# A change to a kernel

A Trainium2 kernel in raw Bass. Each change is traced through the code before it is run; then its result is given, and at the end why.

## The inputs

From the reference program:

~~~python
D_MODEL = 1024
BATCH = 1
SEQ = 256
DEPTH = 2
DEC_BATCH = 8
DEC_SEQ = 8
PAST_LEN = 2048
PAGE_SIZE = 128
N_EVEN = (DEPTH + 1) // 2
N_ODD = DEPTH // 2
RET_HEADS = 4
RET_DK = D_MODEL // 8
RET_DV = D_MODEL // 8
ML_HEADS = 4
ML_DK = D_MODEL // 8
ML_DV = D_MODEL // 8
ML_CONV = 4
HG_HEADS = 8
HG_DK = D_MODEL // 8
HG_DV = D_MODEL // 8
D_FF = 2816
N_EXPERTS = 8
TOP_K = 2
D_FF_EXPERT = 2816
RET_CHUNK = 128
ML_CHUNK = 128
HG_CHUNK = 16
ROPE_BASE = 10000.0
EPS = 1e-6
FORGET_BIAS_LO = 3.0
FORGET_BIAS_HI = 6.0
RET_W = RET_HEADS * RET_DV
ML_W = ML_HEADS * ML_DV
HG_W = HG_HEADS * HG_DV
AB_SPLITS = (RET_HEADS * RET_DK, RET_HEADS * RET_DK, RET_W, RET_W,
             ML_HEADS * ML_DK, ML_HEADS * ML_DK, ML_W, ML_W, ML_HEADS, ML_HEADS)
AB_IN = sum(AB_SPLITS)
C_SPLITS = (HG_HEADS * HG_DK, HG_HEADS * HG_DK, HG_W, HG_W)
C_IN = sum(C_SPLITS)
kernel_name = 'hybrid_retnet_mlstm_hgrn2_moe_step'
~~~

The reference program's inputs, by name, type and shape:

~~~text
x_prompt: float32 [1, 256, 1024]
x_sample: float32 [8, 8, 1024]
state_ret: float32 [1, 8, 4, 128, 128]
state_mlstm_c: float32 [1, 8, 4, 128, 128]
state_mlstm_n: float32 [1, 8, 4, 128]
state_mlstm_m: float32 [1, 8, 4]
state_conv: float32 [1, 8, 3, 1024]
state_hgrn: float32 [1, 8, 8, 128, 128]
ln_mix: float32 [2, 1024]
ln_ffn: float32 [2, 1024]
ln_final: float32 [1024]
w_in_ab: float32 [1, 1024, 4104]
b_gates_ab: float32 [1, 8]
conv_w_ab: float32 [1, 4, 1024]
conv_b_ab: float32 [1, 1024]
ret_gn: float32 [1, 512]
ml_gn: float32 [1, 512]
w_out_ab: float32 [1, 1024, 1024]
w_in_c: float32 [1, 1024, 4096]
hg_lower: float32 [2, 1024]
hg_gn: float32 [1, 1024]
w_out_c: float32 [1, 1024, 1024]
w_ffn_gate: float32 [1, 1024, 2816]
w_ffn_up: float32 [1, 1024, 2816]
w_ffn_down: float32 [1, 2816, 1024]
w_router: float32 [1, 1024, 8]
b_router: float32 [1, 8]
w_moe_gate: float32 [1, 8, 1024, 2816]
w_moe_up: float32 [1, 8, 1024, 2816]
w_moe_down: float32 [1, 8, 2816, 1024]
~~~

## The kernel

This version passes the check below. Parts that the changes do not touch are left out, as marked.

~~~python
import math
from contextlib import ExitStack
import numpy as np
import concourse.bass as bass
from concourse import mybir
F32 = mybir.dt.float32
I32 = mybir.dt.int32
F32R = mybir.dt.float32r
ALU = mybir.AluOpType
ACT = mybir.ActivationFunctionType
AX = mybir.AxisListType
P = 128
D = 1024
KD = D // P
# ... lines 15 to 149 left out
def trunk_kernel(nc, A, O):
    with ExitStack() as ctx:
# ... lines 152 to 154 left out
        def S(name):
            if name not in sems:
                sems[name] = ctx.enter_context(nc.semaphore(name))
            return sems[name]
# ... lines 159 to 194 left out
        Q = region(0, KD, NT)
        K = region(2560, KD, NT)
# ... lines 197 to 214 left out
        LV = [[region(18176 + (2 * s + i) * 4 * NT, 4, NT) for i in range(2)] for s in range(2)]
# ... lines 216 to 367 left out
        def halves(X, j):
            m = 1 << j
            if j >= 3:
                w = X[:, :, 0:TP]
                if j == 7:
                    return w[:, :, 0:P], w[:, :, P:TP], w[:, :, P - 1:P]
                w = w.rearrange("p h (n m) -> p h n m", m=2 * m)
                return w[:, :, :, 0:m], w[:, :, :, m:2 * m], w[:, :, :, m - 1:m]
            w = X.rearrange("p h (n m) -> p (h n) m", m=2 * m)
            return w[:, :, 0:m], w[:, :, m:2 * m], w[:, :, m - 1:m]
        block = ctx.enter_context(nc.Block())
        @block.tensor
        def _(pe):
# ... lines 381 to 553 left out
            def scores(u):
                b = open_bank("dve")
                mm(b[:, 0:TP], K[:, u, 0:P], Q[:, u, 0:TP], start=True, stop=True)
                mm(b[:, TP:TP + P], K[:, u, P:TP], Q[:, u, P:TP], start=True, stop=True)
                ins = mm(b[0:SMP, 384:448], K[:, u, TP:NT], Q[:, u, TP:NT], start=True, stop=True)
                close_bank("dve", ins, ("sc", 0, u))
            def turn_keys(layer, u):
                b = open_bank("act")
                for i, (t0, tn) in enumerate(BLK):
                    ins = nc.tensor.transpose(b[0:tn, i * P:(i + 1) * P], K[:, u, t0:t0 + tn], ident)
# ... lines 564 to 699 left out
                elif name == "center":
                    center(u)
                elif name == "var":
                    head_variances("hn0", u)
                elif name == "mix":
                    head_scale("hn0", u)
                elif name == "conv_out":
                    conv_rows()
                elif name == "n_out":
                    pe.wait_ge(S("n_out"), 1)
                    b = open_bank("act")
                    ins = nc.tensor.transpose(b[0:36, 0:P], NOUT, ident)
                    close_bank("act", ins, "n_out")
            head_variances("hn0", 1)
            def projection_out(kind, src, heads):
                out = {"oab": "mix0_h", "oc": "mix1_h"}[kind]
                w = need_unit(kind, 0, 0)
                b = [open_bank("dve", j) for j in range(2)]
                for k in range(KD):
                    if k == HEADS[1][0]:
                        for u in HEADS[1]:
                            head_scale(heads, u)
                    pe.wait_ge(S(out), k + 1)
                    for j in range(2):
                        ins = product3(b[j][:, 0:NT], [x[:, k, j * P:(j + 1) * P] for x in w], [x[:, k, :] for x in src],
                                       k == 0, k == KD - 1)
                        if k == KD - 1:
                            close_bank("dve", ins, (kind, j))
                used_unit((kind, 0, 0), "dve", (kind, 1))
                for k in range(2, KD):
                    if k % 2 == 0:
                        w = need_unit(kind, k // 4, k % 4 // 2)
                    gemm_tile(w, k % 2 * P, src, "dve", (kind, k), KD)
                    if k % 2:
                        used_unit((kind, k // 4, k % 4 // 2), "dve", (kind, k))
            part.update(act="tail_act", dve="tail_dve")
            projection_out("oab", HA, "hn0")
            HF = (HH_F, HL_F)
            for f in range(FT):
                key = ("ffn", f // 2, f % 2)
                w = need_unit(*key)
                gemm_tile(w, 0, HF, "dve", ("fg", f), KD, "n1_h" if f == 0 else None)
                if f == 0:
                    mean_squares("n1")
                gemm_tile(w, P, HF, "dve", ("fu", f), KD)
                used_unit(key, "dve", ("fu", f))
            for m in range(KD):
                b = open_bank("dve")
                for half in range(2):
                    w = need_unit("fd", m, half)
                    for q in range(FT // 2):
                        k = FT // 2 * half + q
                        if m == 0:
                            pe.wait_ge(S("ff_ready"), k + 1)
                        ins = product3(b[:, 0:NT], [x[:, q, :] for x in w], [x[:, k, :] for x in (FTH, FTL)],
                                       k == 0, k == FT - 1)
                    if half == 0:
                        ins.then_inc(S("fd_half_used"), 1)
                        unit_read[place[("fd", m, 0)]] = (S("fd_half_used"), m + 1)
                close_bank("dve", ins, ("fd", m))
                used_unit(("fd", m, 1), "dve", ("fd", m))
            HC = (HH, HL_C)
            def same_scores(s):
                pe.wait_ge(S("hgrn_k"), 4 * s + 4)
                if s == 0:
                    pe.wait_ge(S("q_silu"), 4)
                else:
                    pe.wait_ge(S("q_silu"), 5)
                for h in range(4 * s, 4 * s + 4, 2):
                    b = open_bank("dve")
                    for j in range(2):
                        for i in range(2):
                            at = slice(i * P, (i + 1) * P)
                            ins = mm(b[:, (2 * j + i) * P:(2 * j + i + 1) * P], K[:, h + j, at], Q[:, h + j, at],
                                     start=True, stop=True)
                    close_bank("dve", ins, ("diag", h))
                b = open_bank("dve")
                for h in range(4):
                    ins = mm(b[0:SMP, h * SMP:(h + 1) * SMP], K[:, 4 * s + h, TP:NT], Q[:, 4 * s + h, TP:NT],
                             start=True, stop=True)
                close_bank("dve", ins, ("diag", s, "s"))
# ... lines 781 to 786 stand in the diff
                        ins = mm(b[:, h * P:(h + 1) * P], L[:, h, 0:P], L[:, h, P:TP], start=True, stop=True)
                    close_bank("dve", ins, ("lv", s, j))
                    return
                for h in range(0, 4, 2):
                    b = open_bank("dve")
                    for q in range(2):
                        for i in range(2):
                            at = slice(i * P, (i + 1) * P)
                            ins = mm(b[:, (2 * q + i) * P:(2 * q + i + 1) * P], L[:, h + q, at], L[:, h + q, at],
                                     start=True, stop=True)
                    close_bank("dve", ins, ("lv", s, j, h) if h == 0 or j < 3 else ("lv", s, j))
                if j < 3:
                    b = open_bank("dve")
                    for h in range(4):
                        ins = mm(b[0:SMP, h * SMP:(h + 1) * SMP], L[:, h, TP:NT], L[:, h, TP:NT], start=True, stop=True)
                    close_bank("dve", ins, ("lv", s, j))
            part.update(tile="tail_dve")
            for n, (name, u) in enumerate(C_STEPS):
                if name in C_GROUP:
                    key = ("c", C_GROUP[name] + u // 4, u % 4 // 2)
                    tile = tile_parts(need_unit(*key), u % 2 * P, HC, "tile", ("c", name, u), KD,
                                      "n2_h" if (name, u) == ("f", 0) else None)
                    def tile_done(key=key, name=("c", name, u)):
                        if name[2] % 2:
                            used_unit(key, "dve", name)
                    if with_next(C_STEPS, n, ("out",)):
                        open_tile.append((tile, tile_done))
                    else:
                        for _ in tile:
                            pass
                        tile_done()
                elif name == "varc":
                    head_variances("hn1", u)
                elif name == "mixc":
                    head_scale("hn1", u)
                elif name == "ms":
                    mean_squares("n2")
                elif name == "rt":
                    token_roots("n2")
                elif name == "v":
                    key = ("c", 4 + u // 6, u // 3 % 2)
                    token_block(need_unit(*key), HC, key, ("V", 1, u // 6), u % 3)
                elif name in ("la", "lb"):
                    if u == 0:
                        same_scores("ab".index(name[1]))
                    else:
                        level_scores("ab".index(name[1]), 8 - u)
                elif name == "turn":
                    pe.wait_ge(S("hgrn_kend"), u // 4 + 1)
                    turn_keys(1, u)
                elif name == "out":
                    after_empty(pe, (("V", 1, u // 4), u % 4 // 2, 2))
                    piece_along(outputs(1, u, PH[:, u, :], lambda: after_empty(pe, ("lv", u // 4, 0)), Q[:, u, TP:NT]))
                elif name == "state":
                    after_empty(pe, (("V", 1, u // 4), u % 4 // 2, 2))
                    state_prompt(1, u)
                    piece_along(state_samples(1, u))
            head_variances("hn1", 1)
            projection_out("oc", (HH, HL_O), "hn1")
            pe.wait_ge(S("router_in"), 32)
            b = open_bank("dve")
            for k in range(KD):
                if k == 4:
                    mean_squares("n3")
                pe.wait_ge(S("n3_value"), k + 1)
                ins = mm(b[0:NE, 0:NT], wrt[:, k, :], U_R[:, k, :], start=(k == 0), stop=(k == KD - 1))
                if k < CREDIT:
                    ins.then_inc(S("unit_used"), 1)
            close_bank("dve", ins, "logit_rows")
            token_roots("n3")
            pe.wait_ge(S("logits_ready"), 1)
            b = open_bank("dve")
            for i, (t0, tn) in enumerate(BLK):
                ins = nc.tensor.transpose(b[0:tn, i * NE:(i + 1) * NE], LGT[:, t0:t0 + tn], ident[0:NE, 0:NE])
            close_bank("dve", ins, "logits")
            for i, (t0, tn) in enumerate(BLK):
                for g in range(2):
                    b = open_bank("act")
                    for k in range(4):
                        ins = nc.tensor.transpose(b[0:tn, k * P:(k + 1) * P], U_R[:, 4 * g + k, t0:t0 + tn], ident)
# ... lines 867 to 903 left out
            def expert_round(it, last):
# ... lines 905 to 921 left out
                def turn(c):
# ... lines 923 to 942 left out
                for p, (kind, c, q) in enumerate(UNITS):
# ... lines 944 to 960 left out
                    if p in after_turn:
                        turn(after_turn[p])
# ... lines 963 to 1068 left out
        def _(act):
# ... lines 1070 to 1140 left out
            def conv_silu(k):
                act.wait_ge(S("conv_sum"), k + 1)
                dst = (Q if k < 4 else K)[:, H4 + k % 4, :]
# ... lines 1144 to 1223 left out
            for name, u in AB_STEPS:
                if name in ("rq", "rk"):
                    split_dense()
                    for h in range(4):
                        if h == 3:
                            split_dense()
                        free(fn((Q, K)[GROUP[name]][:, h, :], take(("ab", GROUP[name], h))[:, 0:NT], ACT.Copy))
# ... lines 1231 to 1303 left out
            def level_exps(s, j):
                act.wait_ge(S(f"level_diff{s}"), 8 - j)
                L = LV[s][j % 2]
                cols = slice(0, TP) if j >= 3 else slice(0, NT)
                fn(L[:, :, cols], L[:, :, cols], ACT.Exp).then_inc(S(f"level_exp{s}"), 1)
            for name, u in C_STEPS:
                if name in ("f", "q") and u < 4:
                    after_empty(act, ("c", name, u))
                    if name == "f":
                        fn(K[:, u, :], K[:, u, :], ACT.Sigmoid).then_inc(S("f_sigmoid"), 1)
                    else:
                        fn(Q[:, u, :], Q[:, u, :], ACT.Silu).then_inc(S("q_silu"), 1)
# ... lines 1316 to 1321 left out
                elif name == "sig":
                    after_empty(act, ("c", "f", 7))
                    fn(K[:, 4:8, :], K[:, 4:8, :], ACT.Sigmoid).then_inc(S("f_sigmoid"), 1)
                elif name == "ln":
                    act.wait_ge(S("hgrn_k"), 4 * u + 4)
                    fn(LV[u][1][:, :, :], LV[u][1][:, :, :], ACT.Ln).then_inc(S("forget_ln"), 1)
                elif name == "silu":
                    after_empty(act, ("c", "q", 7))
                    fn(Q[:, 4:8, :], Q[:, 4:8, :], ACT.Silu).then_inc(S("q_silu"), 1)
# ... lines 1331 to 1336 left out
                elif name == "xend":
                    act.wait_ge(S("end_diff"), u + 1)
                    at = slice(4 * u, 4 * u + 4)
                    fn(LV[u][1][:, :, :], LV[u][1][:, :, :], ACT.Exp).then_inc(S("end_exp"), 1)
                    fn(ES[:, at, :], CUM[:, at, TP:NT], ACT.Exp).then_inc(S("end_exp"), 1)
                elif name == "turn":
# ... lines 1343 to 1444 left out
        def _(dve):
# ... lines 1446 to 1557 left out
            def rope(r):
                X4 = (Q, K)[r][:, 0:H4, :]
# ... lines 1560 to 1589 left out
            def ret_score(u):
                v.tensor_tensor(QE[:, u % 2, :], Q[:, u, TP:NT], qdec[:, u, :], ALU.mult).then_inc(S("qe0"), 1)
# ... lines 1592 to 1596 left out
            def mlstm_score(u):
# ... lines 1598 to 1600 left out
                v.tensor_tensor(QE[:, u % 2, :], Q[:, u, TP:NT], WPS[:, u % 2, :], ALU.mult).then_inc(S("qe0"), 1)
# ... lines 1602 to 1708 left out
                        if tag == "hn1":
                            dve.wait_ge(S("gated1"), u + 1)
                        else:
                            after_empty(dve, ("cen", u))
                        scaled_head(src, tag, u)
                    low(out, u, src, lo)
            def projected_out(kind, tag, row, dst, lo=None, hi=None):
                for k in range(KD):
                    add_to_x((kind, k), k)
                    after_empty(dve, (kind, k))
                    gained(tag, row, k, dst)
                    if k > 0 and lo is not None:
                        low(tag, k - 1, dst, lo, hi)
                    if k > 1:
                        add_squares(tag, k - 1)
                    if k % 2:
                        split_dense()
                if lo is not None:
                    low(tag, KD - 1, dst, lo, hi)
                    add_squares(tag, KD - 1)
                scale_of(tag)
            bound = prm[:, PRM["hg_lower"]:PRM["hg_lower"] + 16].rearrange("p (a b) -> p a b", b=8)
            step(v.tensor_tensor(LBT[:, 2, :], bound[:, 0, :], bound[:, 1, :], ALU.max))
            v.tensor_tensor(LBT[:, 0, :], bound[:, 0, :], LBT[:, 2, :], ALU.subtract)
            v.tensor_tensor(LBT[:, 1, :], bound[:, 1, :], LBT[:, 2, :], ALU.subtract).then_inc(S("lb_max"), 1)
            mix(OR, "hn0", "mix0", HL_A)
            dve.wait_ge(S("lb_exp"), 1)
            step(v.tensor_tensor(LBT[:, 2, :], LBT[:, 0, :], LBT[:, 1, :], ALU.add))
            step(v.reciprocal(LBT[:, 2, :], LBT[:, 2, :]))
            step(v.tensor_tensor(LB, LBT[:, 1, :], LBT[:, 2, :], ALU.mult))
            step(v.tensor_scalar(OMLB, LB, -1.0, 1.0, ALU.mult, ALU.add))
            dve.wait_ge(S("stores"), 16 * 6)
            projected_out("oab", "n1", 0, U_F, HL_F, HH_F)
            for f in range(FT + 1):
                if f < FT:
                    b = take(("fg", f))
                    free(v.tensor_tensor(SG[:, f % NSG, :], b[:, 0:NT], rsq[:, :], ALU.mult))
                if f == FT // 2:
                    v.memset(PH[SMP:P, :, 384:448], 0.0)
                    for i in range(NST):
                        dve.wait_ge(S(f"state_out_{i}"), 16 * len(range(i, KD, NST)))
                if f > 0:
                    dve.wait_ge(S("ff_hi"), f)
                    v.tensor_tensor(FTL[:, f - 1, :], SG[:, (f - 1) % NSG, :], FTH[:, f - 1, :].bitcast(F32),
                                    ALU.subtract).then_inc(S("ff_ready"), 1)
                if f < FT:
                    split_dense()
                    b = take(("fu", f))
                    dve.wait_ge(S("ff_silu"), f + 1)
                    free(v.tensor_tensor(SG[:, f % NSG, :], SG[:, f % NSG, :], b[:, 0:NT], ALU.mult))
            for k in range(KD):
                split_dense()
                b = take(("fd", k))
                free(v.tensor_tensor(SG[:, k % NSG, :], b[:, 0:NT], rsq[:, :], ALU.mult))
                after_empty(dve, ("fd", k))
                v.tensor_tensor(xT[:, k, :], xT[:, k, :], SG[:, k % NSG, :], ALU.add).then_inc(S("fd_added"), 1)
                dve.wait_ge(S("fd_added"), k + 1)
                gained("n2", 8, k, U_C)
                if k > 0:
                    low("n2", k - 1, U_C, HL_C)
                if k > 1:
                    add_squares("n2", k - 1)
                split_dense()
            low("n2", KD - 1, U_C, HL_C)
            add_squares("n2", KD - 1)
            scale_of("n2")
            def forget(h):
                s, i = h // 4, h % 4
                dve.wait_ge(S("f_sigmoid"), h + 1 if s == 0 else 5)
                v.tensor_scalar(LV[s][1][:, i, :], K[:, h, :], OMLB[:, h:h + 1], LB[:, h:h + 1], ALU.mult,
                                ALU.add).then_inc(S("forget"), 1)
                dve.wait_ge(S("forget"), h + 1)
                v.tensor_scalar(K[:, h, :], LV[s][1][:, i, :], -1.0, 1.0, ALU.mult, ALU.add).then_inc(S("hgrn_k"), 1)
            def of_half(X, s, j):
                return halves(X[:, 4 * s:4 * s + 4, :], j)
            def level_differences(s, j):
                ls, lt, _ = halves(LV[s][j % 2], j)
                cs, ct, ref = of_half(CUM, s, j)
                v.tensor_tensor(lt, ct, ref.to_broadcast(list(ct.shape)), ALU.subtract)
                v.tensor_tensor(ls, ref.to_broadcast(list(cs.shape)), cs, ALU.subtract).then_inc(S(f"level_diff{s}"), 1)
# ... lines 1789 to 1796 stand in the diff
                    b = take(("lv", s, j))
                    free(v.tensor_copy(PH[:, 4 * s:4 * s + 4, P:TP], b[:, :].rearrange("p (h n) -> p h n", n=P)))
                    return
                after_empty(dve, ("lv", s, j + 1) if j < 6 else ("diag", s, "s"))
                mask = level[:, j, :].bitcast(mybir.dt.uint32).unsqueeze(1).to_broadcast([P, 2, P])
                for h in range(0, 4, 2):
                    b = take(("lv", s, j, h) if h == 0 or j < 3 else ("lv", s, j))
                    for q in range(2):
                        both = PH[:, 4 * s + h + q, 0:384].rearrange("p (i n) -> p i n", n=P)[:, 0:3:2, :]
                        ins = v.copy_predicated(both, mask, b[:, 2 * q * P:2 * (q + 1) * P].rearrange("p (i n) -> p i n", n=P))
                    free(ins)
                if j < 3:
                    b = take(("lv", s, j))
                    mask = level[0:SMP, j, 0:SMP].bitcast(mybir.dt.uint32).unsqueeze(1).to_broadcast([SMP, 4, SMP])
                    free(v.copy_predicated(PH[0:SMP, 4 * s:4 * s + 4, 384:448], mask,
                                           b[0:SMP, 0:4 * SMP].rearrange("p (h n) -> p h n", n=SMP)))
            def same_scores(s):
                for h in range(4 * s, 4 * s + 4, 2):
                    b = take(("diag", h))
                    for q in range(2):
                        both = PH[:, h + q, 0:384].rearrange("p (i n) -> p i n", n=P)[:, 0:3:2, :]
                        ins = v.tensor_tensor(both, b[:, 2 * q * P:2 * (q + 1) * P].rearrange("p (i n) -> p i n", n=P),
                                              ident.unsqueeze(1).to_broadcast([P, 2, P]), ALU.mult)
                    free(ins)
                b = take(("diag", s, "s"))
                free(v.tensor_tensor(PH[0:SMP, 4 * s:4 * s + 4, 384:448],
                                     b[0:SMP, 0:4 * SMP].rearrange("p (h n) -> p h n", n=SMP),
                                     ident[0:SMP, 0:SMP].unsqueeze(1).to_broadcast([SMP, 4, SMP]), ALU.mult))
            for name, u in C_STEPS:
                if name in C_GROUP:
                    b = take(("c", name, u))
                    if name == "g" and u < 4:
                        after_fill(dve, ("lv", 0, 0))
                    dst = {"f": K, "q": Q, "g": GC}[name]
                    free(v.tensor_tensor(dst[:, u, :], b[:, 0:NT], rsq[:, :], ALU.mult))
                elif name == "wl":
                    split_dense()
                elif name == "v":
                    after_empty(dve, ("n2", "rt"))
                    c, half, i = u // 6, u // 3 % 2, u % 3
                    tn, at = BLK[i][1], 512 * c + 256 * half
                    b = take((("V", 1, c), half, i))
                    free(v.tensor_scalar(V[0:tn, i, at:at + 256], b[0:tn, 0:256], RTOK[0:tn, i:i + 1], None, ALU.mult))
                elif name == "forget":
                    forget(u)
                elif name == "scan":
                    if u == 0:
                        pad_values()
                    dve.wait_ge(S("forget_ln"), u + 1)
                    for h in range(4):
                        ins = v.tensor_tensor_scan(CUM[:, 4 * u + h, :], C("reset"), LV[u][1][:, h, :], 0.0, ALU.mult, ALU.add)
                    step(ins)
                    level_differences(u, 7)
                elif name in ("pa", "pb"):
                    s = "ab".index(name[1])
                    dve.wait_ge(S("q_silu"), 4 + s)
                    level_products(s, 7 - u)
                elif name in ("da", "db"):
                    s = "ab".index(name[1])
                    if u > 1:
                        after_fill(dve, ("lv", s, 9 - u))
                    level_differences(s, 7 - u)
                elif name in ("la", "lb"):
                    s = "ab".index(name[1])
                    if u == 0:
                        same_scores(s)
                    else:
                        level_scores(s, 8 - u)
                elif name == "end":
                    at = slice(4 * u, 4 * u + 4)
                    end = LV[u][1]
                    after_fill(dve, ("lv", u, 1))
                    v.tensor_tensor(end[:, :, 0:TP], CUM[:, at, TP - 1:TP].to_broadcast([P, 4, TP]), CUM[:, at, 0:TP],
                                    ALU.subtract)
                    cs = CUM[:, at, TP:NT].rearrange("p h (b t) -> p h b t", t=TS)
                    v.tensor_tensor(end[:, :, TP:NT].rearrange("p h (b t) -> p h b t", t=TS),
                                    cs[:, :, :, TS - 1:TS].to_broadcast([P, 4, NB, TS]), cs,
                                    ALU.subtract).then_inc(S("end_diff"), 1)
# ... lines 1875 to 1880 stand in the diff
                    dec = ES[:, u, :].rearrange("p (b t) -> p b t", t=TS)[:, :, TS - 1]
                    new_states(1, u, lambda q: dec[:, q:q + 1])
                elif name == "rootc":
                    head_reciprocals("hn1", u)
                elif name == "mixc":
                    dve.wait_ge(S("gated1"), u + 1)
                    scaled_head(OH, "hn1", u)
                elif name == "gate":
                    dve.wait_ge(S("hn1_squares"), u + 1)
                    dve.wait_ge(S("g_silu"), u // 4 + 1)
                    v.scalar_tensor_tensor(out=OH[:, u, :], in0=OH[:, u, :], scalar=prow("hg_gn", u), in1=GC[:, u, :],
                                           op0=ALU.mult, op1=ALU.mult).then_inc(S("gated1"), 1)
            after_fill(dve, ("lv", 1, 0))
            mix(OH, "hn1", "mix1", HL_O)
            v.memset(HN[SMP:P, 2, :], 0.0)
            v.memset(ONE[SMP:P, 2, :], 0.0)
            projected_out("oc", "n3", 8, U_R)
            b = take("logit_rows")
            dve.wait_ge(S("router_in"), 32)
            free(v.tensor_tensor(LGT, b[0:NE, 0:NT], rsq[0:NE, :], ALU.mult))
            after_empty(dve, "logit_rows")
            v.tensor_scalar(LGT, LGT, brt[:, 0:1], None, ALU.add).then_inc(S("logits_ready"), 1)
            step(v.memset(LG[:, :, :], 0.0))
            b = take("logits")
            v.tensor_copy(LG[:, 0:2, :], b[:, 0:16].rearrange("p (i e) -> p i e", e=NE))
            free(v.tensor_copy(LG[0:SMP, 2, :], b[0:SMP, 16:24]))
            after_empty(dve, "logits")
            c1 = CMP[:, :, :].rearrange("p i (e f) -> p (i e) f", f=NE)
            c2 = CM2[:, :, :].rearrange("p i (e f) -> p (i e) f", f=NE)
            for i in range(3):
                other = LG[:, i, :].unsqueeze(1).to_broadcast([P, NE, NE])
                me = LG[:, i, :].unsqueeze(2).to_broadcast([P, NE, NE])
                v.tensor_tensor(c1[:, i * NE:(i + 1) * NE, :], other, me, ALU.is_gt)
                v.tensor_tensor(c2[:, i * NE:(i + 1) * NE, :], other, me, ALU.is_equal)
            v.reduce_max(V1[:, :], LG[:, :, :], AX.X)
            step(v.memset(RND[:, :], 0.0))
            step(v.tensor_tensor(CM2[:, :, :], CM2[:, :, :], C("tie").unsqueeze(1).to_broadcast([P, 3, 64]), ALU.mult))
            step(v.tensor_tensor(CMP[:, :, :], CMP[:, :, :], CM2[:, :, :], ALU.add))
            step(v.tensor_reduce(SELM[:, :, :].rearrange("p i e -> p (i e)"), c1, AX.X, ALU.add))
            v.tensor_scalar(SELM[:, :, :], SELM[:, :, :], 1.5, None, ALU.is_lt).then_inc(S("chosen"), 1)
            v.tensor_tensor(GATE[:, :, :], LG[:, :, :], V1[:, :].unsqueeze(2).to_broadcast([P, 3, NE]),
                            ALU.subtract).then_inc(S("router_diff"), 1)
            step(v.memset(RANK[:, :, :], 0.0))
            b = take("ranks")
            v.tensor_copy(RANK[:, 0:2, :], b[:, 0:2 * NE].rearrange("p (i e) -> p i e", e=NE))
            v.tensor_copy(RANK[0:SMP, 2, :], b[0:SMP, 2 * NE:3 * NE])
            free(v.reduce_max(RND[:, 0:1], b[:, 24:32], AX.X))
            after_empty(dve, "ranks")
            for i, (t0, tn) in enumerate(BLK):
                v.tensor_scalar(ONE[0:tn, i, :], C("slot", tn), RANK[0:tn, i, 0:1], SELM[0:tn, i, 0:1], ALU.is_equal,
                                ALU.mult).then_inc(S("first_slots"), 1)
            over = float((NE - 1) * CAP)
            v.tensor_scalar(ROW1[:, :, :], RANK[:, :, :], CAP - 0.5, over, ALU.is_gt, ALU.mult)
            v.tensor_scalar(ROW2[:, :, :], RANK[:, :, :], 2 * CAP - 0.5, over, ALU.is_gt, ALU.mult)
            base = C("rowbase").rearrange("p (i e) -> p i e", e=NE)
            dve.wait_ge(S("first_slots"), 3)
            step(v.tensor_tensor(RANK[:, :, :], RANK[:, :, :], base, ALU.add))
            step(v.tensor_tensor(ROW1[:, :, :], ROW1[:, :, :], ROW2[:, :, :], ALU.add))
            step(v.scalar_tensor_tensor(out=RANK[:, :, :], in0=RANK[:, :, :], scalar=1.0, in1=ROW1[:, :, :], op0=ALU.add,
                                        op1=ALU.add))
            dve.wait_ge(S("chosen"), 1)
            step(v.tensor_tensor(RANK[:, :, :], RANK[:, :, :], SELM[:, :, :], ALU.mult))
            v.reduce_max(ROW_OF[:, 0, :], RANK[:, :, :], AX.X)
            step(v.tensor_reduce(ROW_OF[:, 1, :], RANK[:, :, :], AX.X, ALU.add))
            step(v.tensor_tensor(ROW_OF[:, 1, :], ROW_OF[:, 1, :], ROW_OF[:, 0, :], ALU.subtract))
            v.tensor_scalar(IDX[:, :, :], ROW_OF[:, :, :], CAP - 1.0, None, ALU.add).then_inc(S("rows_known"), 1)
            v.tensor_scalar(RND[:, 1:2], RND[:, 0:1], CAP + 0.5, 8.0, ALU.is_gt, ALU.mult).then_inc(S("y_free"), 1)
            step(v.tensor_scalar(RND[:, 2:3], RND[:, 0:1], 2 * CAP + 0.5, 8.0, ALU.is_gt, ALU.mult))
            step(v.tensor_tensor(RND[:, 3:4], RND[:, 1:2], RND[:, 2:3], ALU.add))
            step(v.tensor_scalar(NIT[0:1, 1:2], RND[0:1, 3:4], float(NE - 1), None, ALU.add))
            v.tensor_scalar(NIT[0:1, 0:1], RND[0:1, 3:4], float(NE), None, ALU.add).then_inc(S("rounds_known"), 1)
            def split_low(hi, p):
                s, w = STAGE_OF[p], SLOT_OF[p]
                dve.wait_ge(S("unit_hi"), hi)
                n = unit_size(p)
                v.tensor_tensor(WL[w][:, 0:n], STAGE[:, s, 0:n], WH[w][:, 0:n].bitcast(F32), ALU.subtract).then_inc(
                    S("unit_split"), 1)
            def tokens_low(k, g, first):
                dve.wait_ge(S("xg_high"), k + g + 1)
                hi, lo = [X[:, 4 * g:4 * g + 4, :].rearrange("p k n -> p (k n)") for X in (XGH, XGL)]
# ... lines 1961 to 2038 left out
                step(v.reciprocal(SS[0:tn, i:i + 1], SS[0:tn, i:i + 1]))
                v.scalar_tensor_tensor(out=YN[0:tn, i, :], in0=XA[0:tn, i, :], scalar=SS[0:tn, i:i + 1], in1=GAIN[0:tn],
                                       op0=ALU.mult, op1=ALU.mult).then_inc(S("y_rows"), 1)
            for i, (t0, tn) in enumerate(BLK):
                dve.wait_ge(S("x_rows"), i + 1)
                dve.wait_ge(S("half_sum"), i + 4)
                for g in range(2):
                    at = slice(g * 512, (g + 1) * 512)
                    ins = v.tensor_tensor(XA[0:tn, i, at], XA[0:tn, i, at], banks[(0, 2, 6)[i] + g][0:tn, :], ALU.add)
                ins.then_inc(S("sum_rows"), 1)
                if i == 0:
                    dve.wait_ge(S("gain_in"), 16)
                else:
                    scaled(i - 1, P)
            scaled(2, SMP)
        @block.gpsimd
        def _(pool):
            g = nc.gpsimd
            g.memset(XC[:, :, 0:3], 0.0).then_inc(S("history_zero"), 1)
            g.memset(ZERO[:, :], 0.0).then_inc(S("zero"), 1)
            g.memset(WGH[:, :, :].bitcast(F32), 0.0).then_inc(S("zero"), 1)
            g.memset(WGL[:, :, :].bitcast(F32), 0.0).then_inc(S("zero"), 1)
            def src_of(layer, u):
                if layer:
                    return A["state_hgrn"][0, :, u]
                return A["state_ret"][0, :, u] if u < H4 else A["state_mlstm_c"][0, :, u - H4]
            def dst_of(layer, u):
                if layer:
                    return O["hg_s"][0, :, u]
                return O["ret_s"][0, :, u] if u < H4 else O["mc_s"][0, :, u - H4]
            def load_state(layer, u):
                pool.dma_start(ST[:, u % NST], src_of(layer, u).rearrange("b k v -> k b v")).then_inc(
                    S(f"state_in_{layer}_{u % NST}"), 16)
            def store_state(layer, u):
                after_empty(pool, ("ss", layer, u, 1))
                pool.dma_start(dst_of(layer, u).rearrange("b k v -> k b v"), ST[:, u % NST]).then_inc(
                    S(f"state_out_{u % NST}"), 16)
            def spread(layer, u):
                if u >= 1:
                    after_fill(pool, ("ss", layer, u - 1, 1))
                v1 = V[0:SMP, 2, u * DH:(u + 1) * DH].unsqueeze(1).to_broadcast([SMP, NB // 2, DH])
                m = C("hmask", SMP).unsqueeze(2).to_broadcast([SMP, NB // 2, DH])
                g.tensor_tensor(VX[0:SMP], v1, m, ALU.mult).then_inc(S(f"vx{layer}"), 1)
            pool.dma_start(gbias[:, :], A["b_gates_ab"][0].rearrange("(r h) -> h r", r=2),
                          allow_slow_non_contiguous=True).then_inc(S("rows_in"), 16)
            pool.dma_start(mrow[:, :], A["state_mlstm_m"][0].rearrange("b h -> h b"),
                          allow_slow_non_contiguous=True).then_inc(S("rows_in"), 16)
            pool.dma_start(wrt[:, :, :], A["w_router"][0].rearrange("(k p) e -> p k e", p=P)).then_inc(S("router_in"), 16)
            pool.dma_start(brt[:, :], A["b_router"].rearrange("o e -> e o"),
                          allow_slow_non_contiguous=True).then_inc(S("router_in"), 16)
            pool.wait_ge(S("dense_split"), 5)
            for u in range(NST):
                load_state(0, u)
            stored = [0] * NST
            def conv_tail(k):
                after_empty(pool, ("ab", 4 + k // 4, k % 4))
                g.tensor_copy(CT[:, k, 0:3], XC[:, k % 4, TP:SX])
                tail = XC[:, k % 4, SX:XW].rearrange("p (b t) -> p b t", t=3 + TS)[:, :, TS:TS + 3]
                g.tensor_copy(CT[:, k, 3:27].rearrange("p (b t) -> p b t", t=3), tail).then_inc(S("conv_tail"), 1)
            pool.wait_ge(S("history_zero"), 1)
            for name, u in AB_STEPS:
                if name in ("mq", "mk"):
                    conv_tail(4 * (GROUP[name] - 4) + u)
                elif name == "silu" and u >= 4:
                    pool.wait_ge(S("conv_silu"), u + 1)
                    g.tensor_scalar(K[:, u, :], K[:, u, :], DH ** -0.5, None, ALU.mult).then_inc(S("keys_scaled"), 1)
                elif name == "weigh":
                    if u == 0:
                        pool.wait_ge(S("rope_done"), 2)
                        after_empty(pool, (("V", 0, 0), 2))
                    if u >= H4:
                        after_empty(pool, (("V", 0, 1), (u - H4) // 2, 2))
                    spread(0, u)
                elif name == "state":
                    if 1 <= u <= KD - NST:
                        pool.wait_ge(S(f"state_out_{(u - 1) % NST}"), 16 * stored[(u - 1) % NST])
                        load_state(0, u - 1 + NST)
                    store_state(0, u)
                    stored[u % NST] += 1
            after_fill(pool, ("fd", KD - 1))
# ... lines 2119 to 2126 stand in the diff
                elif name == "state":
                    if 1 <= u <= KD - NST:
                        pool.wait_ge(S(f"state_out_{(u - 1) % NST}"), 16 * stored[(u - 1) % NST])
                        load_state(1, u - 1 + NST)
                    store_state(1, u)
                    stored[u % NST] += 1
            pool.wait_ge(S("rows_written"), 16 * NZERO)
            pool.wait_ge(S("rows_known"), 1)
            for i, (t0, tn) in enumerate(BLK):
                after_empty(pool, ("hn", i, 1))
                for j in range(2):
                    row = bass.IndirectOffsetOnAxis(ap=IDX[0:tn, j, i:i + 1], axis=0)
                    g.indirect_dma_start(XD[:, :], row, HN[0:tn, i, :], None).then_inc(S("rows_sent"), 16)
            def fetch(j, dst, name):
                for i, (t0, tn) in enumerate(BLK):
                    row = bass.IndirectOffsetOnAxis(ap=IDX[0:tn, j, i:i + 1], axis=0)
                    g.indirect_dma_start(dst[0:tn, i, :], None, XD[:, :], row).then_inc(S(f"{name}_in_{i}"), 16)
            pool.wait_ge(S("second_written"), 16)
            fetch(1, Y2, "second")
            pool.wait_ge(S("gain_in"), 16)
            fetch(0, Y1, "first")
            for s in range(NST):
                pool.wait_ge(S(f"state_out_{s}"), 16 * stored[s])
_IN = ["x_prompt", "x_sample", "state_ret", "state_mlstm_c", "state_mlstm_n", "state_mlstm_m", "state_conv",
       "state_hgrn", "ln_mix", "ln_ffn", "ln_final", "w_in_ab", "b_gates_ab", "conv_w_ab", "conv_b_ab", "ret_gn",
       "ml_gn", "w_out_ab", "w_in_c", "hg_lower", "hg_gn", "w_out_c", "w_ffn_gate", "w_ffn_up", "w_ffn_down",
       "w_router", "b_router", "w_moe_gate", "w_moe_up", "w_moe_down"]
_OUT = [("y_prompt", (1, TP, D)), ("y_sample", (NB, TS, D)),
        ("ret_p", (1, 1, 4, DH, DH)), ("ret_s", (1, NB, 4, DH, DH)),
        ("mc_p", (1, 1, 4, DH, DH)), ("mc_s", (1, NB, 4, DH, DH)),
        ("mn_p", (1, 1, 4, DH)), ("mn_s", (1, NB, 4, DH)),
        ("mm_p", (1, 1, 4)), ("mm_s", (1, NB, 4)),
        ("conv_p", (1, 1, 3, D)), ("conv_s", (1, NB, 3, D)),
        ("hg_p", (1, 1, HG, DH, DH)), ("hg_s", (1, NB, HG, DH, DH))]
def kernel(**inputs):
    import concourse.bacc as bacc
    from concourse.bass_utils import run_bass_kernel_spmd
    nc = bacc.Bacc("TRN2", target_bir_lowering=False, num_devices=1)
    arrays = {f"in_{name}": np.ascontiguousarray(inputs[name]) for name in _IN}
    arrays["in_cst"] = constants()
    ins = {name[3:]: nc.dram_tensor(name, a.shape, F32, kind="ExternalInput").ap() for name, a in arrays.items()}
    outs = {name: nc.dram_tensor(f"out_{name}", shape, F32, kind="ExternalOutput").ap() for name, shape in _OUT}
    trunk_kernel(nc, ins, outs)
    r = run_bass_kernel_spmd(nc, [arrays], core_ids=[0])
    return tuple(r.results[0][f"out_{name}"] for name, _ in _OUT)
~~~

## The check

Each version is built for the chip and then run in the instruction-level simulator with its race detector on. The run must end, and the outputs must be finite and agree with the reference within bounds. A version can fail by a data race, a semaphore race, a deadlock, NaN or inf, wrong values, a read of memory that it has not written, or a refusal by the build. The simulator fills memory that was never written with NaN and refuses most reads of bytes that still belong to an earlier tile.

## Change 1, to the kernel above

~~~diff
--- before.py
+++ after.py
@@ -781,6 +781,8 @@
             def level_scores(s, j):
                 L = LV[s][j % 2]
                 pe.wait_ge(S(f"level_mul{s}"), 8 - j)
+                if s == 0:
+                    pe.wait_ge(S("level_keys"), 8 - j)
                 if j == 7:
                     b = open_bank("dve")
                     for h in range(4):
@@ -1789,8 +1791,10 @@
             def level_products(s, j):
                 ls, lt, _ = halves(LV[s][j % 2], j)
                 dve.wait_ge(S(f"level_exp{s}"), 8 - j)
-                v.tensor_tensor(lt, lt, of_half(Q, s, j)[1], ALU.mult)
-                v.tensor_tensor(ls, ls, of_half(K, s, j)[0], ALU.mult).then_inc(S(f"level_mul{s}"), 1)
+                ins = v.tensor_tensor(lt, lt, of_half(Q, s, j)[1], ALU.mult)
+                if s == 1:
+                    ins = v.tensor_tensor(ls, ls, of_half(K, s, j)[0], ALU.mult)
+                ins.then_inc(S(f"level_mul{s}"), 1)
             level = C("level").rearrange("p (j n) -> p j n", n=P)
             def level_scores(s, j):
                 if j == 7:
@@ -1875,6 +1879,8 @@
                 elif name == "kend":
                     at = slice(4 * u, 4 * u + 4)
                     dve.wait_ge(S("end_exp"), 2 * u + 2)
+                    if u == 0:
+                        dve.wait_ge(S("level_keys"), KD)
                     v.tensor_tensor(K[:, at, :], K[:, at, :], LV[u][1][:, :, :], ALU.mult).then_inc(S("hgrn_kend"), 1)
                     v.tensor_tensor(Q[:, at, TP:NT], Q[:, at, TP:NT], ES[:, at, :], ALU.mult).then_inc(S("qe1"), 1)
                 elif name == "state":
@@ -2119,8 +2125,16 @@
             for u in range(NST):
                 pool.wait_ge(S(f"state_out_{u}"), 16 * stored[u])
                 load_state(1, u)
+            def key_product(j):
+                ls = halves(LV[0][j % 2], j)[0]
+                pool.wait_ge(S("level_exp0"), 8 - j)
+                g.tensor_tensor(ls, ls, halves(K[:, 0:4, :], j)[0], ALU.mult).then_inc(S("level_keys"), 1)
             for name, u in C_STEPS:
-                if name == "turn":
+                if name == "pa":
+                    if u == 0:
+                        pool.wait_ge(S("hgrn_k"), 4)
+                    key_product(7 - u)
+                elif name == "turn":
                     if u % 2 == 0:
                         after_empty(pool, (("V", 1, u // 4), u % 4 // 2, 2))
                     spread(1, u)
~~~

### Trace

1. The hunks in order.
 - PE `level_scores`: for `s == 0` adds `pe.wait_ge(S("level_keys"), 8 - j)`.
 - DVE `level_products`: for `s == 0` the `ls` multiply by K disappears, and `level_mul0` now rides on the `lt` multiply.
 - DVE `kend`, `u == 0`: adds a wait for `level_keys >= KD`, which is 8.
 - Pool: new `key_product(j)` multiplies the `ls` half of `LV[0][j % 2]` by K heads 0-3, incrementing `level_keys` by 1.
 - Pool's `C_STEPS` loop gains a "pa" arm, with `hgrn_k >= 4` at `u == 0`.

2. PE wait counts. Pool runs `key_product(7 - u)`. Trip u=0 is j=7, which makes `level_keys` 1; u=4 is j=3, making it 5; u=7 is j=0, making it 8. PE waits for 8 - j: 1 at j=7, 5 at j=3, 8 at j=0. The "la" arm calls `level_scores(s, 8 - u)`, with u=0 reserved for `same_scores`, so the levels match. Only Pool increments `level_keys`, one instruction per level. The Trainium skill says that a Pool instruction's completion requires all eight cores, with writes landed, so a count of n means n whole products.

3. Does `level_mul0` still mean what PE needs? It now covers `lt` alone, once per level, in DVE order. PE needs both halves of L: `L[:, h, 0:P]` and `L[:, h, P:TP]` at j=7, mixed blocks below. The second wait supplies the other half. For `s == 1`, `ins` is rebound to the `ls` multiply, so `level_mul1` rides on the last instruction as before. `lt` for s=1 precedes it on the same queue, the arrangement of the old code with the same attachment point.

4. Do DVE and Pool touch the same bytes while both run? At j=7 `halves` gives columns 0:128 to Pool and 128:256 to DVE. At j=3 the blocks are 16 columns, with 0:8 for `ls` and 8:16 for `lt`. At j=0 they are alternate columns over all NT. The halves are disjoint at every level. The third item, `ref`, comes from CUM in `level_differences`, not from LV. K and Q are only read here. A shared SBUF port can delay one engine, but changes no data.

5. Is the input of the Pool multiply ready? `pool.wait_ge(S("level_exp0"), 8 - j)` follows the ACT instruction `fn(L[:, :, cols], ..., ACT.Exp).then_inc(S(f"level_exp{s}"), 1)`. That one covers 0:TP for j>=3 and 0:NT for j<3, just what `halves` reaches. ACT itself waits for `level_diff`, attached to the `ls` difference after the `lt` difference. K heads 0-3 come from `forget`, which increments `hgrn_k` for h in order, each waiting on `forget >= h + 1`. A value of 4 therefore means heads 0-3 are written, and later increments for h 4-7 cannot supply the first four. The K wait persists for all later Pool levels.

6. Is the LV slot reused while Pool still writes it? Slots are j % 2. `LV[0][1]` serves j=7, 5, 3, 1 and `LV[0][0]` serves 6, 4, 2, 0. "da" with u > 1 waits `after_fill(dve, ("lv", s, 9 - u))` before writing level 7 - u: u=2 writes j=5 after lv 7 is filled; u=5 writes j=2 after lv 4; u=7 writes j=0 after lv 2. The fill is on PE's last matmul of that level, and that PE instruction sits behind the `level_keys` wait for the same level. So Pool's write is ordered before PE's read and that before DVE's overwrite. u=1 writes j=6 into the other slot, which no Pool product has touched yet. PE matmuls complete in program order according to the Trainium skill, so the last matmul stands for the earlier heads.

7. What follows the last levels? "end" writes `LV[0][1]` after `after_fill(dve, ("lv", u, 1))`, and PE's level 1 waited for `level_keys >= 7`, so Pool's j=1 product is done. `LV[0][0]` ends with j=0. The "g" arm writes for `u < 4` only after lv (0, 0) is filled, behind `level_keys >= 8`. For j < 3, `("lv", s, j)` is the sample bank, the last one closed, so it covers every head pair.

8. Who overwrites K under Pool's reads? Formerly the K reads and the "kend" overwrite shared DVE; now the reads of heads 0-3 for the `ls` multiply are on Pool. "kend" with u=0 writes `K[:, 0:4, :]`. The new `dve.wait_ge(S("level_keys"), KD)` demands all 8 products, hence all Pool reads of K. `u == 1` writes heads 4-7, which Pool never reads in these products. The Q write in "kend" touches heads 0-3 sample columns, read by DVE's `lt` multiply and PE, neither relocated. The "f" arm for heads 4-7 writes other rows of K. The removed DVE read therefore leaves no unguarded write.

9. Can it deadlock? Pool reaches "pa" after its initial state loads and `after_fill(pool, ("fd", KD - 1))`, none of which depends on level scores. At each "pa" Pool waits on ACT's exponent, which depends on a DVE difference. For j=5 that difference depends on lv 7, needing `level_keys` 1, supplied by a Pool product two levels earlier. "kend" needs 8, which needs only exponents of earlier levels. The definition of `C_STEPS` is left out. The DVE arms already wait for the exponent at the same "pa" entry, so it must be producible before that place. Could a Pool "turn" or "state" for the first half stand before a first-half "pa"? PE's first-half "turn" waits for `hgrn_kend`, raised by "kend", and the K overwrite there must follow the last "pa" on DVE, in one shared list. Pool's spreads and stores for the first half thus come afterwards, and no circle appears.

10. Legality. `g.tensor_tensor` has three SBUF operands and no PSUM. The largest pattern is partition plus h, n, m, the same shape DVE took. The K slice `K[:, 0:4, :]` equals `X[:, 4 * s:4 * s + 4, :]` at s=0, so `p h (n m) -> p (h n) m` divides evenly as before. Pool already runs multiplies on K by `g.tensor_scalar` and tensor products in `spread`. LV's declaration helper is left out; ACT and DVE write it in place without a bitcast. One extra semaphore is created; the total of names cannot be formed from the printed lines.

11. Pool neighbours: successive products use alternate slots, and each core reads only its own 16 partitions, so the Trainium skill's warning about one core reading another's previous output does not apply. Same-slot products two levels apart are separated by PE, DVE and ACT waits.

12. Weighing: every moved access has an ordering path, both for data arriving and for reuse. The riskiest new access is Pool's K read against the "kend" overwrite, closed by `dve.wait_ge(S("level_keys"), KD)`; next is the LV reuse, closed through PE's `level_keys` wait. The multiply is the same operation on the same values. The forecast is that the version passes, the remaining doubt lying in the unseen step list and semaphore total.

Verdict before the run: it passes the check (chance of passing: 88 in 100).

### Result

The version passed the check. It also gave the right result on a Trainium2 chip.

## Why change 1 passed

A near version failed with a semaphore race:

~~~text
SemaphoreRace: PE (I-3656) waits for semaphore $147 level_mul0 >= 2, which can be met by DVE (I-9670) (incremented it to 1), Pool (I-10867) (incremented it to 2) and also by Pool (I-10867) (incremented it to 2), Pool (I-10869) (incremented it to 3): on hardware the wait may pass after either.
~~~

From that version to this one:

~~~diff
--- before.py
+++ after.py
@@ -781,5 +781,7 @@
             def level_scores(s, j):
                 L = LV[s][j % 2]
-                pe.wait_ge(S(f"level_mul{s}"), (8 - j) * (2 if s == 0 else 1))
+                pe.wait_ge(S(f"level_mul{s}"), 8 - j)
+                if s == 0:
+                    pe.wait_ge(S("level_keys"), 8 - j)
                 if j == 7:
                     b = open_bank("dve")
@@ -1878,4 +1880,6 @@
                     at = slice(4 * u, 4 * u + 4)
                     dve.wait_ge(S("end_exp"), 2 * u + 2)
+                    if u == 0:
+                        dve.wait_ge(S("level_keys"), KD)
                     v.tensor_tensor(K[:, at, :], K[:, at, :], LV[u][1][:, :, :], ALU.mult).then_inc(S("hgrn_kend"), 1)
                     v.tensor_tensor(Q[:, at, TP:NT], Q[:, at, TP:NT], ES[:, at, :], ALU.mult).then_inc(S("qe1"), 1)
@@ -2125,5 +2129,5 @@
                 ls = halves(LV[0][j % 2], j)[0]
                 pool.wait_ge(S("level_exp0"), 8 - j)
-                g.tensor_tensor(ls, ls, halves(K[:, 0:4, :], j)[0], ALU.mult).then_inc(S("level_mul0"), 1)
+                g.tensor_tensor(ls, ls, halves(K[:, 0:4, :], j)[0], ALU.mult).then_inc(S("level_keys"), 1)
             for name, u in C_STEPS:
                 if name == "pa":
~~~

The place most easily broken is the join in front of PE's `level_scores`. For heads 0-3 the two halves of L now come from two engines, DVE for `lt` and Pool for `ls`, and PE needs both. The version keeps one semaphore per engine: `level_mul0` is raised only by DVE, `level_keys` only by Pool, and PE waits for `8 - j` on each. Every count then has one meaning.

The near version had Pool increment `level_mul0` too and made PE wait for `(8 - j) * 2`. At j=7 that is 2, the wait in the message. It could be met by one DVE and one Pool increment, or by Pool's I-10867 and I-10869 alone, which the simulated run counted as 2 and 3. In the second case DVE's `lt` need not be done. The rule is that an increment which a wait does not count, but which could help to meet it in place of one that it counts, must be ordered after that wait or after the increments that it counts; here Pool's I-10869 is ordered after neither.

The other order to keep is K's: DVE once read it and later overwrote it in "kend", and now Pool reads it for heads 0-3. `dve.wait_ge(S("level_keys"), KD)` holds the overwrite until Pool's 8 products are done. The near version lacked this wait too; its message does not speak of it, so that effect is not run. Slot reuse is held by `after_fill(dve, ("lv", s, 9 - u))`, since PE's fill follows its `level_keys` wait.

The trace in hindsight. Steps 2 and 3 decide the join, step 8 the overwrite of K. The recount agrees: `level_keys` is 1 at j=7, 5 at j=3 and 8 at j=0, and only `key_product` is printed as raising it.

Step 11's "Same-slot products two levels apart are separated by PE, DVE and ACT waits" holds as a chain: Pool's own wait is `level_exp0`, and the rest goes through ACT's wait on `level_diff0` and DVE's `after_fill`.

Step 9 rests on the left-out `C_STEPS`, and step 10 on the left-out LV helper and semaphore total. The passing build and runs settle the deadlock, legality and semaphore-count doubts for this version.

To carry over. When part of a product moves to a second engine, check that every increment which a wait does not count, but which could help to meet it in place of one that it counts, is ordered after that wait or after the increments that it counts, and that the old engine's later overwrite of a moved operand waits for the new reader.
